# A change to a kernel

A Trainium2 kernel in Tile for eight cores. Each change is traced through the code before it is run; then its result is given, and at the end why.

## The inputs

From the reference program:

~~~python
D_MODEL = 1024
BATCH = 1
SEQ = 1024
DEPTH = 1
PLE_DIM = 256
EPS = 1e-6
NEG = -1e30
GDN_HEADS = 4
GDN_DK = 128
GDN_DV = 128
GDN_CONV = 4
GDN_CHUNK = 64
NSA_HEADS = 8
NSA_GROUPS = 2
NSA_HPG = NSA_HEADS // NSA_GROUPS
NSA_DK = 64
NSA_DV = 64
CMP_LEN = 32
CMP_STRIDE = 16
CMP_HIDDEN = 256
SEL_BLOCK = 64
SEL_TOPN = 16
SEL_QCHUNK = 64
WINDOW = 512
WIN_QBLOCK = 128
FORCED_SCORE = 1e9
D_FF = 2816
FFN_CONV = 3
IN_SPLITS = (
    GDN_HEADS * GDN_DK,
    GDN_HEADS * GDN_DK,
    GDN_HEADS * GDN_DV,
    GDN_HEADS * GDN_DV,
    GDN_HEADS,
    GDN_HEADS,
    NSA_HEADS * NSA_DK,
    NSA_GROUPS * NSA_DK,
    NSA_GROUPS * NSA_DV,
    NSA_GROUPS * NSA_DK,
    NSA_GROUPS * NSA_DV,
    NSA_GROUPS * NSA_DK,
    NSA_GROUPS * NSA_DV,
    NSA_HEADS * 3,
    2 * D_MODEL,
)
D_IN = sum(IN_SPLITS)
kernel_name = 'hybrid_gdn_nsa_convffn_layer'
~~~

The reference program's inputs, by name, type and shape, before any split over the cores:

~~~text
x: bfloat16 [1, 1024, 1024]
p: bfloat16 [1, 1, 1024, 256]
norm_mix_pre: bfloat16 [1, 1024]
w_in: bfloat16 [1, 1024, 5408]
conv_qkv: bfloat16 [1, 4, 1536]
a_log: bfloat16 [1, 4]
dt_bias: bfloat16 [1, 4]
gdn_norm: bfloat16 [1, 128]
cmp_pos_k: bfloat16 [1, 32, 64]
cmp_w1_k: bfloat16 [1, 2048, 256]
cmp_w2_k: bfloat16 [1, 256, 64]
cmp_pos_v: bfloat16 [1, 32, 64]
cmp_w1_v: bfloat16 [1, 2048, 256]
cmp_w2_v: bfloat16 [1, 256, 64]
w_a2d: bfloat16 [1, 512, 1024]
w_b2d: bfloat16 [1, 512, 1024]
w_o: bfloat16 [1, 1024, 1024]
norm_mix_post: bfloat16 [1, 1024]
norm_ffn_pre: bfloat16 [1, 1024]
w_up: bfloat16 [1, 1024, 5632]
conv_ffn: bfloat16 [1, 3, 5632]
conv_ffn_b: bfloat16 [1, 5632]
w_down: bfloat16 [1, 2816, 1024]
norm_ffn_post: bfloat16 [1, 1024]
w_ple: bfloat16 [1, 256, 1024]
w_ple_gate: bfloat16 [1, 1024, 1024]
norm_ple_post: bfloat16 [1, 1024]
~~~

## The kernel

This version passes the check below. Parts that the changes do not touch are left out, as marked.

~~~python
import numpy as np
import ml_dtypes
from concourse import mybir
import concourse.bass as bass
from concourse.libnrt import PhysicalAddress, get_dma_mask_from_physical, logical_to_physical_core_id
F32 = mybir.dt.float32
BF = mybir.dt.bfloat16
A = mybir.ActivationFunctionType
OP = mybir.AluOpType
AX = mybir.AxisListType.X
NEG = -1e30
EPS = 1e-6
O_QA, O_KA, O_VA, O_ZA, O_BA, O_AA, O_QB = 0, 512, 1024, 1536, 2048, 2052, 2056
O_KCM, O_VCM, O_KSL, O_VSL, O_KWI, O_VWI, O_GN, O_GM = 2568, 2696, 2824, 2952, 3080, 3208, 3336, 3360
DBG = None
def input_shard_spec():
    return {}
def _consts():
    bf = ml_dtypes.bfloat16
    p = np.arange(128)[:, None]
    f = np.arange(128)[None, :]
    parts = {}
# ... lines 23 to 65 left out
    aug = np.concatenate([qa, ka, ca], 2).astype(bf)
    return cb, off, cf, aug
def kernel(tc, ins, outs):
    nc = tc.nc
    V, S, G, T, SY = nc.vector, nc.scalar, nc.gpsimd, nc.tensor, nc.sync
# ... lines 71 to 80 left out
    ds = bass.ds
    def dbg(name, ap):
        if DBG is not None:
            DBG(nc, name, ap)
    import contextlib
    seg_es = [contextlib.ExitStack()]
    def seg(set_name):
        seg_es[0].close()
        seg_es[0] = contextlib.ExitStack()
        ld = S.preload_act_table_set(set_name)
        tc.keep_in_program_order(ld)
        seg_es[0].enter_context(tc.issue_after(ld.ins))
    SET_LE, SET_SILU, SET_GELU, SET_TANH = "natural_log_exp_and_others", "silu_and_others", "gelu_apprx_tanh_and_others", "exp_and_others"
    x = ins["x"][0]
    w_in = ins["w_in"][0]
    es = contextlib.ExitStack()
    outer = contextlib.ExitStack()
# ... lines 98 to 102 left out
    def wchunk(shape, pool=None):
        pool = pool or wp
        return pool.tile(shape, BF, tag="wc", name="wc")
    CB = cst.tile([128, cb.shape[1]], BF, name="CB")
    idt = cst.tile([128, 128], BF, name="idt")
    CF = cst.tile([128, 256], F32, name="CF")
    def C(k):
        o, n = off[k]
        return CB[:, o:o + n]
    ident = idt[:]
    def bc(ap, shape):
        return ap.to_broadcast(shape)
    rows0 = cst.tile([32, 128], BF, name="rows0")
    rows1 = cst.tile([64, 128], BF, name="rows1")
    V.memset(rows0[:], 0.0)
    V.memset(rows1[:], 0.0)
    ones_b = cst.tile([128, 128], BF, name="ones_b")
    V.memset(ones_b[:], 1.0)
    epsb = cst.tile([128, 4], F32, name="epsb")
# ... lines 122 to 126 left out
    pv = cst.tile([128, 128], F32, name="pv")
    cw0 = cst.tile([128, 88], F32, name="cw0")
    cw1 = cst.tile([128, 88], F32, name="cw1")
    zm = cst.tile([128, 9], F32, name="zm")
    V.memset(zm[:], 1.0)
    V.memset(zm[:, 0:1], 0.0)
    mhalf = cst.tile([128, 1], F32, name="mhalf")
    V.memset(mhalf[:], -0.5)
    hmask = cst.tile([128, 1], F32, name="hmask")
    V.tensor_copy(hmask[:], zm[:, ds(pid, 1)])
    hfm = cst.tile([128, 1], F32, name="hfm")
    V.tensor_copy(hfm[:], zm[:, ds(half, 1)])
    YAs = keep.tile([128, 10, 130], BF, name="YAs")
    YBs = keep.tile([64, 8, 130], BF, name="YBs")
    YAr = keep.tile([128, 8, 130], BF, name="YAr")
    YA = keep.tile([128, 4, 130], BF, name="YA")
    YB = keep.tile([128, 4, 130], BF, name="YB")
    gT = keep.tile([128, 16, 130], BF, name="gT")
    xres = keep.tile([128, 8, 130], BF, name="xres")
    pT = keep.tile([128, 2, 128], BF, name="pT")
# ... lines 147 to 151 left out
    def pbank(tag, shape=None, dt=F32, bufs=None):
        return ps.tile(shape or [128, 512], dt, tag=tag, bufs=bufs, name="ps_" + tag)
    def pj(shape=None, dt=F32):
        return pbank("pj", shape, dt, 2)
    def pg(shape=None, dt=F32):
        return pbank("pg", shape, dt, 3)
    def pn(shape=None, dt=F32):
        return pbank("pn", shape, dt, 3)
    def b2(name, shape=None):
        return sb.tile(shape or [128, 1024], BF, tag="b2", bufs=4, name=name)
    def g1(name, shape=None, tag="rot", bufs=3):
        return sb.tile(shape or [128, 4, 128], BF, tag=tag, bufs=bufs, name=name)
    def g2(name):
        return g1(name, tag=name, bufs=1)
    seg(SET_LE)
    xh4 = sb.tile([4, 1024], BF, name="xh4")
    SY.dma_start(out=xh4[:], in_=x[ds((half * 512 + 1020) % 1024, 4), :])
    SY.dma_start(out=idt[:], in_=cb_d[:, 0:128])
    row8 = lambda nm: ins[nm][0].rearrange("(k p) -> k p", p=128)
    S.dma_start(out=rows0[0:8, :], in_=row8("norm_mix_pre"))
    cq = ins["conv_qkv"][0]
    for i, o in ((0, 0), (1, 512), (2, 1024)):
        S.dma_start(out=rows0[8 + 4 * i:12 + 4 * i, :], in_=cq[:, ds(gh * 128 + o, 128)])
    xts = []
    for t in range(4):
        xt = sb.tile([128, 1024], BF, tag="b2", bufs=4, name="xt")
# ... lines 178 to 180 left out
    wch = wi.tile([128, 8, 4, 128], BF, name="wch")
    wn = wi.tile([128, 8, 512], BF, name="wn")
    wtn = wi.tile([128, 8, 140], BF, name="wtn")
    wba = wi.tile([128, 8, 2], BF, name="wba")
    xT = wi.tile([128, 8, 516], BF, name="xT")
    xTn = wi.tile([128, 8, 256], BF, name="xTn")
    def wload(eng, dst, start, n):
        eng.dma_start(out=dst, in_=wv[:, :, ds(start, n)])
    wload(SY, wch[:, :, 0, :], gh * 128 + O_KA, 128)
# ... lines 190 to 202 left out
    for r, nm in enumerate(["norm_mix_post", "norm_ffn_pre"]):
        SY.dma_start(out=rows1[8 * r:8 * r + 8, :], in_=row8(nm))
    SY.dma_start(out=rows1[32:33, :], in_=ins["gdn_norm"][:, :])
    adt = sb.tile([128, 2], BF, name="adt")
    SY.dma_start(out=adt[:, 0:1], in_=ins["a_log"][0:1, ds(gh, 1)].partition_broadcast(128).rearrange("p a b -> p (a b)"))
    SY.dma_start(out=adt[:, 1:2], in_=ins["dt_bias"][0:1, ds(gh, 1)].partition_broadcast(128).rearrange("p a b -> p (a b)"))
    SY.dma_start(out=CF[:], in_=cf_d[:, :])
    SY.dma_start(out=CB[:, 128:], in_=cb_d[:, 128:])
    QA = sb.tile([68, 1024], BF, name="QA")
    KS = sb.tile([68, 1024], BF, name="KS")
    KW = sb.tile([68, 1024], BF, name="KW")
    KC = sb.tile([68, 64], BF, name="KC")
    V.memset(KC[:], 0.0)
    av = aug_d[ds(pid, 1), :, :].rearrange("a r n -> (a r) n")
    SY.dma_start(out=QA[64:68, :], in_=av[:, 0:1024])
    SY.dma_start(out=KS[64:68, :], in_=av[:, 1024:2048])
    SY.dma_start(out=KW[64:68, :], in_=av[:, 1024:2048])
    SY.dma_start(out=KC[64:68, :], in_=av[:, 2048:2112])
    posr = sb.tile([32, 128], BF, name="posr")
    SY.dma_start(out=posr[0:16, :], in_=ins["cmp_pos_k"][0].rearrange("(c e) d -> c (e d)", e=2))
    SY.dma_start(out=posr[16:32, :], in_=ins["cmp_pos_v"][0].rearrange("(c e) d -> c (e d)", e=2))
    w2 = sb.tile([128, 2, 2, 64], BF, name="w2")
    SY.dma_start(out=w2[:, 0, :, :], in_=ins["cmp_w2_k"][0].rearrange("(h p) d -> p h d", p=128))
    SY.dma_start(out=w2[:, 1, :, :], in_=ins["cmp_w2_v"][0].rearrange("(h p) d -> p h d", p=128))
    EX = sb.tile([128, 792], BF, name="EX")
    gmw = []
    def gmload(c):
        wt = wchunk([128, 8, 512])
        if c >= 2:
            G.tensor_copy(wt[0:1, 0, 0:1], EX[0:1, 0:1])
        SY.dma_start(out=wt[:], in_=wv[:, :, O_GM + 512 * c:O_GM + 512 * c + 512])
        gmw.append(wt)
# ... lines 235 to 239 left out
    NW = lambda r, k: pv[:, 8 * r + k:8 * r + k + 1]
    ssx = sb.tile([128, 5], F32, name="ssx")
    rx = sb.tile([128, 5], F32, name="rx")
    def xrms(t, xt, n):
        junk = sb.tile([128, 1024], BF, tag="junk", bufs=1, name="junk")
        S.activation(junk[0:n], xt[:], A.Square, accum_out=ssx[0:n, t:t + 1])
        S.activation(rx[0:n, t:t + 1], ssx[0:n, t:t + 1], A.Ln, scale=1.0 / 1024, bias=epsb[0:n, 0:1])
        return S.activation(rx[0:n, t:t + 1], rx[0:n, t:t + 1], A.Exp, scale=-0.5)
    nw0 = bc(pv[:, 64:72].unsqueeze(2), [128, 8, 128])
    xrms(4, xh4, 4)
    xs = sb.tile([128, 1024], BF, tag="xs", bufs=2, name="xs")
# ... lines 251 to 257 left out
    for t in range(4):
        with contextlib.ExitStack() as order:
            if last is not None:
                order.enter_context(tc.issue_after(last.ins))
            last = xrms(t, xts[t], 128)
        dgx = sb.tile([128, 128], BF, tag="dgx", bufs=2, name="dgx")
# ... lines 264 to 276 left out
    xown = sb.tile([128, 1024], BF, tag="xs", bufs=2, name="xown")
    SY.dma_start(out=xown[:], in_=x[ds(blk * 128, 128), :])
    V.tensor_copy(xTn[:], xT[:, :, ds(quart * 256 + 4, 256)])
    def proj(i):
        p = pj()
        for k in range(8):
            T.matmul(p[:], lhsT=wch[:, k, i, :], rhs=xT[:, k, 4:516], start=(k == 0), stop=(k == 7))
        return p
    dg = sb.tile([128, 3, 4, 128], BF, name="dg")
    for i in range(3):
# ... lines 287 to 289 left out
    def gproj(i):
        raw = sb.tile([128, 515], BF, tag="raw", bufs=2, name="raw")
# ... lines 292 to 296 left out
        p = proj(i)
        V.tensor_copy(raw[:, 3:515], p[:])
        q = pg()
        for c in range(4):
            T.matmul(q[:], lhsT=dg[:, i, c, :], rhs=raw[:, c:c + 512], start=(c == 0), stop=(c == 3))
        S.activation(sil[:], q[:], A.Silu)
        return sil
    seg(SET_SILU)
    kT = gproj(0)
    VS = sb.tile([128, 8, 65], BF, name="VS")
    VW = sb.tile([128, 8, 65], BF, name="VW")
    G.memset(VS[:, :, 64:65], 1.0)
    G.memset(VW[:, :, 64:65], 1.0)
    ba = sb.tile([128, 4, 2], F32, name="ba")
    gtr = sb.tile([128, 8, 3], F32, name="gtr")
    pba = pj([128, 4, 2])
    for t in range(4):
        for k in range(8):
            T.matmul(pba[:, t, :], lhsT=xT[:, k, 4 + 128 * t:132 + 128 * t], rhs=wba[:, k, :], start=(k == 0), stop=(k == 7))
    V.tensor_copy(ba[:], pba[:])
    qT = gproj(1)
    vT = gproj(2)
    sz = g1("sz", [128, 512], "sz", 1)
    p = proj(3)
    S.activation(sz[:], p[:], A.Silu)
    seg(SET_LE)
    pt = pg([128, 64], BF)
    T.transpose(pt[:], rows1[:], ident[0:64, 0:64])
    V.tensor_copy(pv[:, 8:64], pt[:, 0:56])
    QX = sb.tile([64, 8, 256], BF, name="QX")
    EXr = wi.tile([128, 8, 792], BF, name="EXr")
    QR = wi.tile([64, 8, 256], BF, name="QR")
    for m in (2, 3, 0, 1):
        p = pj([128, 256])
        for k in range(8):
            T.matmul(p[:], lhsT=wn[:, k, 128 * m:128 * m + 128], rhs=xTn[:, k, :], start=(k == 0), stop=(k == 7))
        if m == 2:
            V.tensor_copy(EX[:, 0:256], p[:])
        elif m == 3:
            for q in range(2):
                for c2 in range(2):
                    V.tensor_copy(EX[64 * c2:64 * c2 + 64, 256 + 128 * q:384 + 128 * q], p[64 * q:64 * q + 64, :].rearrange("p (n c) -> p n c", c=2)[:, :, c2])
        else:
            for j in range(2):
                V.tensor_scalar(QX[:, 2 * m + j, :], p[64 * j:64 * j + 64, :], 0.125, None, op0=OP.mult)
    V.tensor_copy(QX[:, 4:8, :], QX[:, 0:4, :])
    p = pj([128, 2, 140])
    for t in range(2):
        for k in range(8):
            T.matmul(p[:, t, :], lhsT=xTn[:, k, 128 * t:128 * t + 128], rhs=wtn[:, k, :], start=(k == 0), stop=(k == 7))
    V.tensor_copy(EX[:, 512:768].rearrange("p (t f) -> p t f", t=2), p[:, :, 0:128])
    V.tensor_copy(EX[:, 768:792].rearrange("p (t f) -> p t f", t=2), p[:, :, 128:140])
    ALL = [list(range(8))]
    with tc.collective(replica_groups=ALL, shared_outs=[EXr[:], QR[:]], sems=2, stream="kv") as cc:
        r0, r1 = cc.sems
        i0 = cc.remote_dma_broadcast_einops(EXr[:], EX[:], remote_sem=r0, repeat="R p f -> S p R f")
        i1 = cc.remote_dma_broadcast_einops(QR[:], QX[:], remote_sem=r1, rearrange="R p S f -> S p R f")
        cc.wait_inc(r0, i0, acquire=[EXr[:]])
        cc.wait_inc(r1, i1, acquire=[QR[:]])
    w1c = []
    for q in range(2):
        wt = wchunk([128, 16, 256])
        G.tensor_copy(wt[0:1, 0, 0:1], EX[0:1, 0:1])
        SY.dma_start(out=wt[:], in_=ins[("cmp_w1_k", "cmp_w1_v")[q]][0].rearrange("(c p) h -> p c h", p=128))
        w1c.append(wt)
    for c in range(2, 4):
        gmload(c)
    xhal = sb.tile([16, 128], BF, name="xhal")
    SY.dma_start(out=xhal[:], in_=x[ds((blk * 128 + 1022) % 1024, 2), :].rearrange("r (k p) -> (r k) p", p=128))
    pown = sb.tile([128, 256], BF, name="pown")
    SY.dma_start(out=pown[:], in_=ins["p"][0, 0][ds(blk * 128, 128), :])
    crow0 = sb.tile([88, 128], BF, name="crow0")
    crow1 = sb.tile([88, 128], BF, name="crow1")
    cfr = ins["conv_ffn"][0]
    for r in range(2):
        SY.dma_start(out=crow0[44 * r:44 * r + 44, :], in_=cfr[r].rearrange("(i p) -> i p", p=128))
    SY.dma_start(out=crow1[0:44, :], in_=cfr[2].rearrange("(i p) -> i p", p=128))
    SY.dma_start(out=crow1[44:88, :], in_=ins["conv_ffn_b"][0].rearrange("(i p) -> i p", p=128))
    wab = []
    wt = wchunk([128, 4, 1024])
    SY.dma_start(out=wt[:], in_=ins["w_a2d"][0].rearrange("(k p) n -> p k n", p=128))
    wab.append(wt)
    wt = wchunk([128, 4, 1024])
    src = ins["w_b2d"][0].rearrange("(r i1 i0) n -> r i0 i1 n", r=8, i1=4)
    for r in range(8):
        SY.dma_start(out=wt[16 * r:16 * r + 16, :, :], in_=src[r])
    wab.append(wt)
    wo = []
    wo_v = ins["w_o"][0].rearrange("(k p) n -> p k n", p=128)
    for c in range(2):
        wt = wchunk([128, 8, 512])
        SY.dma_start(out=wt[:], in_=wo_v[:, :, 512 * c:512 * c + 512])
        wo.append(wt)
    xTo = sb.tile([128, 8, 130], BF, name="xTo")
    G.tensor_copy(xTo[:], xT[:, :, ds(gh * 128 + 2, 130)])
    for c0 in range(0, 16, 3):
        n = min(3, 16 - c0)
        p = pj([128, 3, 130])
        for ci in range(n):
            c = c0 + ci
            for k in range(8):
                T.matmul(p[:, ci, :], lhsT=gmw[c // 4][:, k, 128 * (c % 4):128 * (c % 4) + 128], rhs=xTo[:, k, :], start=(k == 0), stop=(k == 7))
        gx = sb.tile([128, 512], F32, tag="junk", bufs=1, name="gx")[:, 0:390].rearrange("p (a b) -> p a b", a=3)
        S.activation(gx[:, 0:n, :], p[:, 0:n, :], A.Exp, scale=-1.0)
        G.tensor_scalar(gx[:, 0:n, :], gx[:, 0:n, :], 3e38, None, op0=OP.min)
        S.activation(gx[:, 0:n, :], gx[:, 0:n, :], A.Ln, bias=one1)
        S.activation(gT[:, c0:c0 + n, :], gx[:, 0:n, :], A.Exp, scale=-1.0)
    pt = pj([128, 8, 128], BF)
    for k in range(8):
        T.transpose(pt[:, k, :], xown[:, 128 * k:128 * k + 128], ident)
    V.tensor_copy(xres[:, :, 2:130], pt[:])
    pt = pj([128, 2, 8], BF)
    T.transpose(pt[:].rearrange("p r k -> p (r k)"), xhal[:], ident[0:16, 0:16])
    V.tensor_scalar(xres[:, :, 0:2], pt[:].rearrange("p r k -> p k r"), hmask[:], None, op0=OP.mult)
    pt = pj([128, 2, 128], BF)
    for k in range(2):
        T.transpose(pt[:, k, :], pown[:, 128 * k:128 * k + 128], ident)
    V.tensor_copy(pT[:], pt[:])
    for cr, cw in ((crow0, cw0), (crow1, cw1)):
        pt = pj([128, 88], BF)
        T.transpose(pt[:], cr[:], ident[0:88, 0:88])
        V.tensor_copy(cw[:], pt[:])
    posT = sb.tile([128, 32], F32, name="posT")
    pp = pj([128, 32], BF)
    T.transpose(pp[:], posr[:], ident[0:32, 0:32])
    V.tensor_copy(posT[:], pp[:])
    hp = contextlib.ExitStack()
    hp.enter_context(tc.high_priority(offset=100000))
    NCH = 4
    sc = lambda n, k=NCH: sb.tile([128, k], F32, name=n)
    z2 = sb.tile([128, 2, NCH], F32, name="z2")
    adf = sc("adf", 2)
    V.tensor_copy(adf[:], adt[:])
    V.tensor_scalar(z2[:, 0, :], ba[:, :, 1], adf[:, 1:2], None, op0=OP.add)
    V.tensor_scalar(z2[:, 1, :], ba[:, :, 0], -1.0, None, op0=OP.mult)
    zr = sb.tile([128, 2, NCH], F32, name="zr")
    V.tensor_scalar(zr[:], z2[:], 0.0, None, op0=OP.max)
    za = sb.tile([128, 2, NCH], F32, name="za")
    V.scalar_tensor_tensor(za[:], z2[:], -1.0, z2[:], op0=OP.mult, op1=OP.min)
    S.activation(za[:], za[:], A.Exp)
    S.activation(za[:], za[:], A.Ln, bias=one1)
    V.tensor_add(za[:], za[:], zr[:])
    ea = sc("ea", 1)
    S.activation(ea[:], adf[:, 0:1], A.Exp)
    gg = sc("gg")
    V.tensor_scalar(gg[:], za[:, 0, :], ea[:, 0:1], -1.0, op0=OP.mult, op1=OP.mult)
    pgc = pg([128, 2, NCH])
    T.matmul(pgc[:, 0, :], lhsT=CF[:, 0:128], rhs=gg[:], start=True, stop=True)
    T.matmul(pgc[:, 1, :], lhsT=CF[:, 128:256], rhs=gg[:], start=True, stop=True)
    gc = sb.tile([128, 2, NCH], F32, name="gc")
    V.tensor_copy(gc[:], pgc[:])
    ssq = pg([128, 2, NCH])
    for i, src in ((0, kT), (1, qT)):
        sqt = g1("sqt", [128, 512])
        V.tensor_tensor(sqt[:], src[:], src[:], op=OP.mult)
        for n in range(NCH):
            T.matmul(ssq[:, i, n:n + 1], lhsT=sqt[:, 128 * n:128 * n + 128], rhs=ones_b[:, 0:1], start=True, stop=True)
    lr = sb.tile([128, 2, NCH], F32, name="lr")
    S.activation(lr[:], ssq[:], A.Ln, bias=eps1)
    q3 = sb.tile([128, 3, NCH], F32, name="q3")
    lrk = sc("lrk")
    V.tensor_scalar(lrk[:], lr[:, 0, :], -0.5, None, op0=OP.mult)
    V.tensor_sub(q3[:, 0, :], lrk[:], gc[:, 0, :])
    V.tensor_add(q3[:, 1, :], lrk[:], gc[:, 0, :])
    V.tensor_sub(q3[:, 1, :], q3[:, 1, :], za[:, 1, :])
    V.scalar_tensor_tensor(q3[:, 2, :], lr[:, 1, :], -0.5, gc[:, 0, :], op0=OP.mult, op1=OP.add)
    V.tensor_scalar(q3[:, 2, :], q3[:, 2, :], float(-0.5 * np.log(128.0)), None, op0=OP.add)
    sp = sb.tile([128, 3, 3, NCH], BF, name="sp")
    rem = sb.tile([128, 3, NCH], F32, name="rem")
    V.tensor_copy(sp[:, :, 0, :], q3[:])
    V.tensor_sub(rem[:], q3[:], sp[:, :, 0, :])
    V.tensor_copy(sp[:, :, 1, :], rem[:])
    V.tensor_sub(rem[:], rem[:], sp[:, :, 1, :])
    V.tensor_copy(sp[:, :, 2, :], rem[:])
    prow = pg([12, 3, 128], BF)
    for i in range(3):
        T.transpose(prow[:, i, :], sp[:, i, :, :].rearrange("p a b -> p (a b)"), ident)
    rws = sb.tile([12, 3, 128], BF, name="rws")
    V.tensor_copy(rws[:], prow[:])
    ex = sb.tile([128, 4, NCH], F32, name="ex")
    V.tensor_scalar(ex[:, 0, :], za[:, 1, :], -1.0, None, op0=OP.mult)
    V.tensor_copy(ex[:, 1, :], q3[:, 1, :])
    V.tensor_add(ex[:, 2, :], q3[:, 0, :], gc[:, 1, :])
    V.tensor_copy(ex[:, 3, :], gc[:, 1, :])
    S.activation(ex[:], ex[:], A.Exp)
    sel = C("sel").rearrange("p (n j) -> p n j", n=NCH)[0:12]
    LT, QKT, qd = g2("LT"), g2("QKT"), g2("qd")
    mask4 = lambda k: bc(C(k).unsqueeze(1), [128, 4, 128])
    def decay(row, mask):
        e = pg([128, 4, 128])
        for n in range(4):
            T.matmul(e[:, n, :], lhsT=rws[:, 0, :], rhs=sel[:, n, :], start=True, stop=False)
            T.matmul(e[:, n, :], lhsT=sel[:, n, :], rhs=rws[:, row, :], start=False, stop=False)
            T.matmul(e[:, n, :], lhsT=ident, rhs=C(mask), start=False, stop=True)
        E = g1("E")
        S.activation(E[:], e[:], A.Exp)
        return E
    E1 = decay(1, "LE")
    kk = pg([128, 4, 128])
    for n in range(4):
        kc_ = kT[:, 128 * n:128 * n + 128]
        T.matmul(kk[:, n, :], lhsT=kc_, rhs=kc_, start=True, stop=True)
    V.tensor_tensor(LT[:], kk[:], E1[:], op=OP.mult)
    TT = [None, None]
    TM = [None, None]
    identb = bc(ident.unsqueeze(1), [128, 2, 128])
    identb4 = bc(ident.unsqueeze(1), [128, 4, 128])
    hs = lambda tag: sb.tile([128, 2, 128], BF, tag=tag, name=tag, bufs=2)
# ... lines 505 to 514 left out
            tt = hs("tt%d" % b)
            if l == 0:
                V.tensor_tensor(tt[:], identb, m[:, 2 * b:2 * b + 2, :], op=OP.add)
                TT[b], TM[b] = tt, yn
                continue
            if l < 6:
                ptm = pg([128, 2, 128])
                for n in range(2):
                    T.matmul(ptm[:, n, :], lhsT=TT[b][:, n, :], rhs=yn[:, n, :], start=True, stop=True)
                tm = hs("tm%d" % b)
                S.copy(tm[:], ptm[:])
                TM[b] = tm
            ptt = pg([128, 2, 128])
            for n in range(2):
                T.matmul(ptt[:, n, :], lhsT=yn[:, n, :], rhs=TT[b][:, n, :], start=True, stop=True)
            if b == 0:
                S.copy(tt[:], ptt[:])
            else:
                V.tensor_copy(tt[:], ptt[:])
            TT[b] = tt
    TTn = lambda n: TT[n // 2][:, n % 2, :]
    hp.close()
    gsl = ds(grp * 4, 4)
    v2 = lambda ap: ap.rearrange("p (a b f) -> p a b f", a=2, b=2)
    w2_ = lambda ap: ap.rearrange("p (b a) f -> p a b f", a=2)
    V.tensor_copy(v2(KS[0:64, :]), w2_(EXr[0:64, gsl, 0:256]))
    V.tensor_copy(v2(QA[0:64, :]), w2_(QR[:, gsl, :]))
    V.tensor_copy(v2(KW[0:64, :]), w2_(EXr[64:128, gsl, 0:256]))
    for br, VV in ((0, VS), (1, VW)):
        for a in range(2):
            V.tensor_copy(VV[:, 4 * a:4 * a + 4, 0:64].rearrange("p (b c) f -> p b c f", b=2),
                          EXr[:, ds(grp * 4 + a, 2, step=2), 512:768].rearrange("p b (c f) -> p b c f", c=2)[:, :, :, 64 * br:64 * br + 64])
    gt12 = sb.tile([128, 8, 12], F32, name="gt12")
    for a in range(2):
        V.tensor_copy(gt12[:, 4 * a:4 * a + 4, :].rearrange("p (b c) f -> p b c f", b=2),
                      EXr[:, ds(grp * 4 + a, 2, step=2), 768:792].rearrange("p b (c f) -> p b c f", c=2))
    V.tensor_copy(gtr[:], gt12[:, :, ds((pid % 4) * 3, 3)])
    X1 = b2("X1", [128, 2, 64, 8])
    X2 = b2("X2", [128, 2, 64, 8])
    for X, po_ in ((X1, 0), (X2, 8)):
        for q in range(2):
            for a in range(2):
                G.tensor_tensor(X[:, q, 32 * a:32 * a + 32, :].rearrange("p (b n) c -> p b n c", b=2),
                                EXr[:, ds(grp * 4 + a, 2, step=2), 256 + 128 * q:384 + 128 * q].rearrange("p b (n c) -> p b n c", c=8),
                                bc(posT[:, 16 * q + po_:16 * q + po_ + 8].unsqueeze(1).unsqueeze(1), [128, 2, 16, 8]), op=OP.add)
    phs = pj([128, 4, 64])
    for q in range(2):
        for hd in range(2):
            for c in range(16):
                rhs = X1[:, q, 0:63, c] if c < 8 else X2[:, q, 1:64, c - 8]
                T.matmul(phs[:, 2 * q + hd, 0:63], lhsT=w1c[q][:, c, 128 * hd:128 * hd + 128], rhs=rhs, start=(c == 0), stop=(c == 15))
    hid = sb.tile([128, 4, 64], BF, name="hid")
    GC = 2.0 * 0.7978845608028654
    hx = sb.tile([128, 4, 64], F32, tag="tmp", name="hx", bufs=2)
    hu = sb.tile([128, 4, 64], F32, tag="tmp", name="hu", bufs=2)
    for sl in (slice(0, 4),):
        V.tensor_copy(hx[:, sl, 0:63], phs[:, :, 0:63])
        V.tensor_tensor(hu[:, sl, 0:63], hx[:, sl, 0:63], hx[:, sl, 0:63], op=OP.mult)
        V.tensor_scalar(hu[:, sl, 0:63], hu[:, sl, 0:63], 0.044715, 1.0, op0=OP.mult, op1=OP.add)
        V.tensor_tensor(hu[:, sl, 0:63], hu[:, sl, 0:63], hx[:, sl, 0:63], op=OP.mult)
        V.tensor_scalar(hu[:, sl, 0:63], hu[:, sl, 0:63], -50.0, None, op0=OP.max)
        S.activation(hu[:, sl, 0:63], hu[:, sl, 0:63], A.Exp, scale=-GC)
        S.activation(hu[:, sl, 0:63], hu[:, sl, 0:63], A.Ln, bias=one1)
        S.activation(hu[:, sl, 0:63], hu[:, sl, 0:63], A.Exp, scale=-1.0)
        V.tensor_tensor(hid[:, sl, 0:63], hu[:, sl, 0:63], hx[:, sl, 0:63], op=OP.mult)
    VC = sb.tile([64, 65], BF, name="VC")
    G.memset(VC[:], 0.0)
    pkc = pj([64, 2, 64])
    for hd in range(2):
        T.matmul(pkc[:, 0, 0:63], lhsT=w2[:, 0, hd, :], rhs=hid[:, hd, 0:63], start=(hd == 0), stop=(hd == 1))
    for hd in range(2):
        T.matmul(pkc[0:63, 1, :], lhsT=hid[:, 2 + hd, 0:63], rhs=w2[:, 1, hd, :], start=(hd == 0), stop=(hd == 1))
    V.tensor_copy(KC[0:64, 0:63], pkc[:, 0, 0:63])
    V.tensor_copy(VC[0:63, 0:64], pkc[0:63, 1, :])
    G.memset(VC[:, 64:65], 1.0)
    dbg("KC", KC[:]); dbg("VC", VC[:])
    mp = sb.tile([128, 3, 8, 2], F32, name="mp")
    V.memset(mp[:], -3e38)
    nm = sb.tile([128, 3, 8], BF, name="nm")
    mm = sb.tile([128, 3, 8], F32, name="mm")
    def negmax(br, g_):
        gs = slice(4 * g_, 4 * g_ + 4)
        V.tensor_tensor(mm[:, br, gs], mp[:, br, gs, 0], mp[:, br, gs, 1], op=OP.max)
        V.tensor_scalar(nm[:, br, gs], mm[:, br, gs], -1e29, -1.0, op0=OP.max, op1=OP.mult)
    def pass1(i):
        for br, K in ((1, KS), (2, KW)):
            k0 = 0 if br == 1 else max(0, i - 4)
            tiles = list(range(k0, i + 1))
            for s0 in range(0, len(tiles), 4):
                ts = tiles[s0:s0 + 4]
                p = pn()
                w = 128 * len(ts)
                masks = [(ts.index(i), "GT")] if i in ts else []
                if br == 2 and i - 4 in ts:
                    masks.append((ts.index(i - 4), "LE"))
                T.matmul(p[:, 0:w], lhsT=QA[:, 128 * i:128 * i + 128], rhs=K[:, 128 * ts[0]:128 * ts[0] + w], start=True, stop=not masks)
                for mi, (o, m) in enumerate(masks):
                    T.matmul(p[:, 128 * o:128 * o + 128], lhsT=ident, rhs=C(m), start=False, stop=mi == len(masks) - 1)
                V.reduce_max(mp[:, br, i, s0 // 4:s0 // 4 + 1], p[:, 0:w], axis=AX)
    gt = sb.tile([128, 8, 3], F32, name="gt")
    S.activation(gt[:], gtr[:], A.Exp, scale=-1.0)
    V.tensor_scalar(gt[:], gt[:], 1.0, None, op0=OP.add)
    for i in range(8):
        pass1(i)
        if i == 3:
            negmax(1, 0)
            negmax(2, 0)
    negmax(1, 1)
    negmax(2, 1)
    Wp, KTl, Vp = g2("Wp"), g2("KTl"), g2("Vp")
    pk = pg([128, 4, 128], BF)
    for n in range(4):
        T.transpose(pk[:, n, :], kT[:, 128 * n:128 * n + 128], ident)
    V.tensor_tensor(Wp[:], pk[:], bc(ex[:, 1, :].unsqueeze(2), [128, 4, 128]), op=OP.mult)
    V.tensor_tensor(KTl[:], pk[:], bc(ex[:, 2, :].unsqueeze(2), [128, 4, 128]), op=OP.mult)
    pk = pg([128, 4, 128], BF)
    for n in range(4):
        T.transpose(pk[:, n, :], vT[:, 128 * n:128 * n + 128], ident)
    V.tensor_tensor(Vp[:], pk[:], bc(ex[:, 0, :].unsqueeze(2), [128, 4, 128]), op=OP.mult)
    E2 = decay(2, "LT")
    kq = pg([128, 4, 128])
    for n in range(4):
        T.matmul(kq[:, n, :], lhsT=kT[:, 128 * n:128 * n + 128], rhs=qT[:, 128 * n:128 * n + 128], start=True, stop=True)
    V.tensor_tensor(QKT[:], kq[:], E2[:], op=OP.mult)
    e3 = pg([128, 4, 128])
    for n in range(4):
        T.matmul(e3[:, n, :], lhsT=sel[:, n, :], rhs=rws[:, 2, :], start=True, stop=True)
    E3 = g1("E3")
    S.activation(E3[:], e3[:], A.Exp)
    V.tensor_tensor(qd[:], qT[:].rearrange("p (n j) -> p n j", n=4), E3[:], op=OP.mult)
    Wc, WcT, U0, AT = g2("Wc"), g2("WcT"), g2("U0"), g1("AT", tag="LT", bufs=1)
    p1 = pg([128, 4, 128])
    for n in range(4):
        T.matmul(p1[:, n, :], lhsT=TTn(n), rhs=Wp[:, n, :], start=True, stop=True)
    S.copy(Wc[:], p1[:])
    p2 = pg([128, 4, 128])
    for n in range(4):
        T.matmul(p2[:, n, :], lhsT=TTn(n), rhs=Vp[:, n, :], start=True, stop=True)
    S.copy(U0[:], p2[:])
    p4 = pg([128, 4, 128])
    for n in range(4):
        T.matmul(p4[:, n, :], lhsT=Wc[:, n, :], rhs=KTl[:, n, :], start=True, stop=True)
    S.activation(AT[:], p4[:], A.Copy, scale=-1.0)
    p3 = pg([128, 4, 128])
    for n in range(4):
        T.matmul(p3[:, n, :], lhsT=Wp[:, n, :], rhs=TTn(n), start=True, stop=True)
    S.copy(WcT[:], p3[:])
    def scan(S0b, S0f, n_steps, tag):
        Sb = [S0b]
        f = S0f
        for n in range(n_steps):
            pS = pg([128, 128])
            zero = Sb[n] is None
            T.matmul(pS[:], lhsT=KTl[:, n, :], rhs=U0[:, n, :], start=True, stop=zero)
            if not zero:
                T.matmul(pS[:], lhsT=AT[:, n, :], rhs=Sb[n], start=False, stop=True)
            nb_ = sb.tile([128, 128], BF, name="Sb%s%d" % (tag, n))
            if zero:
                V.tensor_copy(nb_[:], pS[:])
            else:
                V.scalar_tensor_tensor(nb_[:], f, ex[:, 3, n:n + 1], pS[:], op0=OP.mult, op1=OP.add)
            Sb.append(nb_[:])
            if n < n_steps - 1:
                nf = sb.tile([128, 128], F32, tag="Sf", bufs=2, name="Sf")
                if zero:
                    V.tensor_copy(nf[:], pS[:])
                else:
                    V.scalar_tensor_tensor(nf[:], f, ex[:, 3, n:n + 1], pS[:], op0=OP.mult, op1=OP.add)
                f = nf[:]
        return Sb
    Sl = scan(None, None, 4, "l")
    Srv = b2("Srv", [128, 8, 128])
    with tc.collective(replica_groups=ALL, shared_outs=[Srv[:]], sems=1, stream="scan") as cc:
        (recv,) = cc.sems
        inc = cc.remote_dma_broadcast_einops(Srv[:], Sl[4], remote_sem=recv, repeat="R p f -> S p R f")
        cc.wait_inc(recv, inc, acquire=[Srv[:]])
    S0f = sb.tile([128, 128], F32, name="S0f")
    S0b = sb.tile([128, 128], BF, name="S0b")
    sidx = (pid + 7) % 8
    V.tensor_scalar(S0b[:], Srv[:, ds(sidx, 1), :].rearrange("p a b -> p (a b)"), hfm[:], None, op0=OP.mult)
    V.tensor_scalar(S0f[:], Srv[:, ds(sidx, 1), :].rearrange("p a b -> p (a b)"), hfm[:], None, op0=OP.mult)
    Sb = scan(S0b[:], S0f[:], 3, "g")
    U = g1("U")
    oT = g1("oT", [128, 512])
    osq = g1("osq", [128, 512])
    G.memset(YAs[:], 0.0)
    G.memset(YBs[:, 0, 0:2], 0.0)
    pu = pg([128, 4, 128])
    for n in range(4):
        T.matmul(pu[:, n, :], lhsT=WcT[:, n, :], rhs=Sb[n], start=True, stop=True)
    V.tensor_tensor(U[:], U0[:], pu[:], op=OP.subtract)
    po = pg([128, 4, 128])
    for n in range(4):
        T.matmul(po[:, n, :], lhsT=Sb[n], rhs=qd[:, n, :], start=True, stop=False)
        T.matmul(po[:, n, :], lhsT=U[:, n, :], rhs=QKT[:, n, :], start=False, stop=True)
    pof = po[:].rearrange("p a b -> p (a b)")
    S.activation(osq[:], pof, A.Square)
    pss = pg([128, 512])
    T.matmul(pss[:], lhsT=ones_b[:], rhs=osq[:], start=True, stop=True)
    rg = sb.tile([128, 512], F32, name="rg")
    S.activation(rg[:], pss[:], A.Ln, scale=1.0 / 128, bias=eps1)
    S.activation(rg[:], rg[:], A.Exp, scale=-0.5)
    V.scalar_tensor_tensor(oT[:], pof, pv[:, 40:41], sz[:], op0=OP.mult, op1=OP.mult)
    yat = g1("yat")
    V.tensor_tensor(yat[:], oT[:].rearrange("p (s f) -> p s f", s=4), rg[:].rearrange("p (s f) -> p s f", s=4), op=OP.mult)
# ... lines 720 to 724 left out
    acc = sb.tile([128, 8, 64], F32, name="acc")
    yb = sb.tile([128, 8, 64], BF, name="yb")
    den = sb.tile([128, 3, 8], F32, name="den")
    for g_ in range(2):
        for br in (1, 2, 0):
            K = (KC, KS, KW)[br]
            if br == 0 and g_ == 0:
                p = pn()
                T.matmul(p[:], lhsT=ident, rhs=C("mc"), start=True, stop=False)
                for i in range(8):
                    T.matmul(p[:, 64 * i:64 * i + 64], lhsT=QA[:, 128 * i:128 * i + 128], rhs=KC[:], start=False, stop=(i == 7))
                V.reduce_max(mp[:, 0, :, 0], p[:].rearrange("p (i n) -> p i n", n=64), axis=AX)
                negmax(0, 0)
                negmax(0, 1)
            dm = sb.tile([128, 4, 128], BF, tag="dm", name="dm", bufs=3)
# ... lines 740 to 742 left out
            if br == 0:
                p = pn([64, 512])
                T.matmul(p[:], lhsT=K[:], rhs=QA[:, 512 * g_:512 * g_ + 512], start=True, stop=False)
                T.matmul(p[:], lhsT=ident[0:64, 0:64], rhs=C("mct")[0:64, 512 * g_:512 * g_ + 512], start=False, stop=False)
                T.matmul(p[:], lhsT=ones_b[:, 0:64], rhs=dmf, start=False, stop=True)
                P = sb.tile([64, 512], BF, tag="PT", name="PC", bufs=6)
# ... lines 749 to 751 left out
            else:
# ... lines 753 to 760 left out
                for kt, lo, hi in spans:
                    w = 128 * (hi - lo + 1)
                    p = pn()
                    o = 128 * (lo - 4 * g_)
                    T.matmul(p[:, 0:w], lhsT=K[:, 128 * kt:128 * kt + 128], rhs=QA[:, 128 * lo:128 * lo + w], start=True, stop=False)
                    if lo == kt:
                        T.matmul(p[:, 0:128], lhsT=ident, rhs=C("LT"), start=False, stop=False)
# ... lines 768 to 770 left out
                    P = sb.tile([128, 512], BF, tag="PT", name="PT", bufs=6)
# ... lines 772 to 781 left out
            else:
                tmp = sb.tile([128, 4, 64], F32, tag="tmp", name="tmp", bufs=2)
# ... lines 784 to 797 left out
    dbg("YBs", YBs[:])
    with tc.collective(replica_groups=ALL, shared_outs=[YAr[:]], sems=1, stream="ya") as cc:
        (recv,) = cc.sems
        inc = cc.remote_dma_broadcast_einops(YAr[:], YAs[:, 0:8, :], remote_sem=recv, rearrange="R p S f -> S p R f")
# ... lines 802 to 804 left out
    groups = ((0, 3), (3, 3), (6, 2))
    for c0, n in groups:
        p = pn([128, 3, 130])
        for ci in range(n):
            for k in range(4):
                T.matmul(p[:, ci, :], lhsT=wab[0][:, k, 128 * (c0 + ci):128 * (c0 + ci) + 128], rhs=YA[:, k, :], start=(k == 0), stop=(k == 3))
        with tc.issue_after(yb_done.ins):
            V.tensor_tensor(gT[:, c0:c0 + n, :], gT[:, c0:c0 + n, :], p[:, 0:n, :], op=OP.mult)
    with tc.collective(replica_groups=ALL, shared_outs=[YB[:]], sems=1, stream="yb") as cc:
        (recv,) = cc.sems
        inc = cc.remote_dma_broadcast_einops(YB[:], YBs[:], remote_sem=recv, rearrange="R (a b) S f -> S (R b) a f", sizes={"a": 4, "b": 16})
# ... lines 816 to 822 left out
    nq = [0]
    def wchunk2(shape):
        i = nq[0]
        nq[0] += 1
        return wchunk(shape, wp if i < 2 else wq if i < 8 else wz if i < 9 else wp if i < 15 else wq)
    wuv = ins["w_up"][0].rearrange("(k p) (g n) -> p k g n", p=128, g=2)
    wup, wdn, wpg = [], [], []
    wdv = ins["w_down"][0].rearrange("(k p) n -> p k n", p=128)
    wpgv = ins["w_ple_gate"][0].rearrange("(k p) n -> p k n", p=128)
    def gate(wt, src):
        G.tensor_copy(wt, src.rearrange("p (a b) -> p a b", b=1))
    for q, kind in enumerate("uuuuuudduduuduuddggp"):
# ... lines 835 to 855 left out
        else:
            wpl = wchunk2([128, 2, 1024])
            SY.dma_start(out=wpl[:], in_=ins["w_ple"][0].rearrange("(k p) n -> p k n", p=128))
    w3r = pb.tile([128, 1024], BF, name="w3r")
    w4r = pb.tile([128, 1024], BF, name="w4r")
    for wr, nm in ((w3r, "norm_ffn_post"), (w4r, "norm_ple_post")):
        G.tensor_copy(wr[0:1, 0:2], YB[0:1, 0, 0:2])
        SY.dma_start(out=wr[:], in_=ins[nm][0:1, :].partition_broadcast(128).rearrange("p a b -> p (a b)"))
    mx = pb.tile([128, 8, 130], BF, name="mx")
    bank = lambda tag, shape, n: psb.tile(shape, F32, tag=tag, bufs=n, name="psb_" + tag)
    for c0, n in groups:
        p = bank("mm", [128, 3, 130], 3)
        for ci in range(n):
            for k in range(4):
                T.matmul(p[:, ci, :], lhsT=wab[1][:, k, 128 * (c0 + ci):128 * (c0 + ci) + 128], rhs=YB[:, k, :], start=(k == 0), stop=(k == 3))
        m = pb.tile([128, 3, 130], BF, tag="mxt", name="mxt", bufs=3)
        V.tensor_tensor(m[:, 0:n, :], gT[:, 8 + c0:8 + c0 + n, :], p[:, 0:n, :], op=OP.mult)
        V.tensor_tensor(mx[:, c0:c0 + n, :], gT[:, c0:c0 + n, :], m[:, 0:n, :], op=OP.add)
    dbg("mx", mx[:])
    def sumsq_rsqrt(sq, ncol, scale, name):
        p = bank("mm", [128, ncol], 3)
        for k in range(8):
            T.matmul(p[:], lhsT=ones_b[:], rhs=sq[:, k, :], start=(k == 0), stop=(k == 7))
        r = pb.tile([128, ncol], F32, name="r_" + name)
        S.activation(r[:], p[:], A.Ln, scale=scale, bias=eps1)
        rb = pb.tile([128, ncol], BF, name="rb_" + name)
        S.activation(rb[:], r[:], A.Exp, scale=-0.5)
        return rb
    wpb = bank("dn0", [128, 512], 1)
    def warm(rhs, n):
        for _ in range(n):
            T.matmul(wpb[:, 0:130], lhsT=ident[0:rhs.shape[0], :], rhs=rhs, start=True, stop=True)
    sq = pb.tile([128, 8, 130], BF, tag="sq", name="sq", bufs=2)
    mow = pb.tile([128, 8, 130], BF, name="mow")
    nwb = lambda r: bc(pv[:, 8 * r:8 * r + 8].unsqueeze(2), [128, 8, 130])
    for c0, n in groups:
        p = bank("up", [128, 3, 130], 3)
        for ci in range(n):
            c = c0 + ci
            for k in range(8):
                T.matmul(p[:, ci, :], lhsT=wo[c // 4][:, k, 128 * (c % 4):128 * (c % 4) + 128], rhs=mx[:, k, :], start=(k == 0), stop=(k == 7))
        S.activation(sq[:, c0:c0 + n, :], p[:, 0:n, :], A.Square)
        V.tensor_tensor(mow[:, c0:c0 + n, :], p[:, 0:n, :], nwb(1)[:, c0:c0 + n, :], op=OP.mult)
    r1 = sumsq_rsqrt(sq, 130, 1.0 / 1024, "mo")
    warm(sq[:, 7, :], 36)
    h1 = pb.tile([128, 8, 130], BF, name="h1")
    sq2 = pb.tile([128, 8, 130], BF, tag="sq", name="sq2", bufs=2)
    h1w = pb.tile([128, 8, 130], BF, name="h1w")
# ... lines 904 to 914 left out
    for q in range(2):
        sl = slice(4 * q, 4 * q + 4)
        with tc.issue_after(sq_done.ins):
            V.tensor_tensor(h1w[:, sl, :], h1[:, sl, :], nwb(2)[:, sl, :], op=OP.mult)
    hn = pb.tile([128, 8, 130], BF, name="hn")
# ... lines 920 to 923 left out
    ff = pb.tile([128, 22, 128], BF, name="ff")
    h1b = pb.tile([128, 8, 130], BF, tag="sq", name="h1b", bufs=2)
    h1t = pb.tile([128, 1024], BF, name="h1t")
    ptb = lambda: psb.tile([128, 8, 128], BF, tag="mm", bufs=3, name="ptb")
    pd = [bank("dn%d" % j, [128, 512], 1) for j in range(2)]
    for i in range(22):
        halves = []
        for gi in range(2):
# ... lines 932 to 935 left out
            t0 = pb.tile([128, 128], F32, tag="t0", name="t0", bufs=4)
            S.activation(t0[:], p[:, 2:130], A.Identity, scale=cw1[:, ch:ch + 1], bias=cw1[:, 44 + ch:45 + ch])
            t1 = pb.tile([128, 128], F32, tag="t1", name="t1", bufs=4)
            V.scalar_tensor_tensor(t1[:], p[:, 1:129], cw0[:, 44 + ch:45 + ch], t0[:], op0=OP.mult, op1=OP.add)
            t2 = pb.tile([128, 128], F32 if gi == 0 else BF, tag="t2%d" % gi, name="t2", bufs=4)
            V.scalar_tensor_tensor(t2[:], p[:, 0:128], cw0[:, ch:ch + 1], t1[:], op0=OP.mult, op1=OP.add)
            halves.append(t2)
        ge = pb.tile([128, 128], BF, tag="ge", name="ge", bufs=4)
# ... lines 944 to 955 left out
    NP = 4
    PW = 1024 // NP
# ... lines 958 to 967 left out
    jk = pb.tile([128, 8, 130], BF, tag="sq", name="jk", bufs=2)[:].rearrange("p a b -> p (a b)")
    ss = pb.tile([128, 4], F32, name="ss")
    rr = pb.tile([128, 4], F32, name="rr")
    def rsq(c, n, eps):
        G.tensor_scalar(rr[:, 3:4], ss[:, 0:1], eps, None, op0=OP.add)
        for k in range(1, n):
            G.tensor_tensor(rr[:, 3:4], rr[:, 3:4], ss[:, k:k + 1], op=OP.add)
        G.tensor_tensor(rr[:, c:c + 1], rr[:, 3:4], mhalf[:], op=OP.pow)
        return rr[:, c:c + 1]
    pw = pb.tile([128, 1024], F32, tag="pw", name="pw")
    for j in range(2):
# ... lines 979 to 984 left out
    h2b = pb.tile([128, 1024], BF, name="h2b")
    h2T = pb.tile([128, 8, 128], BF, name="h2T")
    pt2 = [psb.tile([128, 4, 128], BF, tag=tg, bufs=3, name="pt2") for tg in ("mm", "up")]
# ... lines 988 to 993 left out
    e = pb.tile([128, 8, 130], F32, tag="tmo", name="e")[:].rearrange("p a b -> p (a b)")
    th = pb.tile([128, 1024], F32, tag="pw", name="th")
# ... lines 996 to 1015 left out
    for k in range(128):
        me = k % 8
        if me:
            src, dst = logical_to_physical_core_id(k), logical_to_physical_core_id(k - me)
            route[k] = (PhysicalAddress.from_phys(dst), get_dma_mask_from_physical(src, dst))
    with tc.collective(replica_groups=ALL, shared_outs=[every[0][:], every[1][:]], sems=NP) as cc:
        for arm in tc.SwitchCoreId([mybir.EngineType.Pool], n=128):
            me = arm.logical % 8
# ... lines 1024 to 1039 left out
~~~

## The check

Each version is built for the chip and then run in the instruction-level simulator with its race detector on. The run must end, and the outputs must be finite and agree with the reference within bounds. A version can fail by a data race, a semaphore race, a deadlock, NaN or inf, wrong values, a read of memory that it has not written, or a refusal by the build. The simulator fills memory that was never written with NaN and refuses most reads of bytes that still belong to an earlier tile. Tile gives a tile its slot at its first write; tiles of one tag take their slots in the order in which the code first writes them, while other ready work may be reordered; a deadlock over slots is found when the kernel is built.

## Change 1, to the kernel above

~~~diff
--- before.py
+++ after.py
@@ -389,7 +389,7 @@
         wo.append(wt)
     xTo = sb.tile([128, 8, 130], BF, name="xTo")
     G.tensor_copy(xTo[:], xT[:, :, ds(gh * 128 + 2, 130)])
-    for c0 in range(0, 16, 3):
+    def gmix(c0):
         n = min(3, 16 - c0)
         p = pj([128, 3, 130])
         for ci in range(n):
@@ -401,6 +401,8 @@
         G.tensor_scalar(gx[:, 0:n, :], gx[:, 0:n, :], 3e38, None, op0=OP.min)
         S.activation(gx[:, 0:n, :], gx[:, 0:n, :], A.Ln, bias=one1)
         S.activation(gT[:, c0:c0 + n, :], gx[:, 0:n, :], A.Exp, scale=-1.0)
+    gmix(0)
+    gmix(3)
     pt = pj([128, 8, 128], BF)
     for k in range(8):
         T.transpose(pt[:, k, :], xown[:, 128 * k:128 * k + 128], ident)
@@ -607,20 +609,24 @@
                 masks = [(ts.index(i), "GT")] if i in ts else []
                 if br == 2 and i - 4 in ts:
                     masks.append((ts.index(i - 4), "LE"))
-                T.matmul(p[:, 0:w], lhsT=QA[:, 128 * i:128 * i + 128], rhs=K[:, 128 * ts[0]:128 * ts[0] + w], start=True, stop=not masks)
+                mi_ = T.matmul(p[:, 0:w], lhsT=QA[:, 128 * i:128 * i + 128], rhs=K[:, 128 * ts[0]:128 * ts[0] + w], start=True, stop=not masks)
                 for mi, (o, m) in enumerate(masks):
                     T.matmul(p[:, 128 * o:128 * o + 128], lhsT=ident, rhs=C(m), start=False, stop=mi == len(masks) - 1)
                 V.reduce_max(mp[:, br, i, s0 // 4:s0 // 4 + 1], p[:, 0:w], axis=AX)
+        return mi_
     gt = sb.tile([128, 8, 3], F32, name="gt")
     S.activation(gt[:], gtr[:], A.Exp, scale=-1.0)
     V.tensor_scalar(gt[:], gt[:], 1.0, None, op0=OP.add)
     for i in range(8):
-        pass1(i)
+        p1_last = pass1(i)
         if i == 3:
             negmax(1, 0)
             negmax(2, 0)
     negmax(1, 1)
     negmax(2, 1)
+    with tc.issue_after(p1_last.ins):
+        for c0 in range(6, 16, 3):
+            gmix(c0)
     Wp, KTl, Vp = g2("Wp"), g2("KTl"), g2("Vp")
     pk = pg([128, 4, 128], BF)
     for n in range(4):
~~~

### Trace

1. The diff, in order.
   - Hunk 1: the loop `for c0 in range(0, 16, 3)` becomes the function `gmix(c0)`. It touches the `pj` PSUM tag, the `junk` tag (one slot), `gT`, `gmw` and `xTo`.
   - Hunk 2: `gmix(0)` and `gmix(3)` run at the old place.
   - Hunk 3: `pass1` keeps its opening matmul as `mi_` and returns it. `p1_last` receives it, and the remaining calls run under `tc.issue_after(p1_last.ins)` after the last `negmax`.
   - No semaphore, shape or tile size is altered.

2. Coverage of `gT`. The early calls give c0=0 (c 0..2) and c0=3 (c 3..5). `range(6, 16, 3)` gives 6, 9, 12, 15; n is 3, 3, 3, and min(3, 1)=1 for the last. Columns 6..8, 9..11, 12..14 and 15 follow. All 16 are written once, as before.

3. Is any `gT` column read before the late writes? The visible readers are `V.tensor_tensor(gT[:, c0:c0 + n, :], ...)` after the `ya` collective and, in the `mx` loop, `gT[:, 8 + c0:...]` and `gT[:, c0:c0 + n, :]`. All are traced later than the late calls, so Tile records a read-after-write on each. Closed by that trace order.

4. Names inside the function. `n`, `p`, `c`, `gx` are local; `gmw`, `xTo`, `gT`, `one1` are closure names, and none is visibly rebound before the late calls. `gmw[c // 4]` needs indices 0 to 3. `gmload(c)` for 2 and 3 is printed above; the calls for 0 and 1 lie in omitted lines, and `gmw[0]` and `gmw[1]` were indexed in the same order already. `xTo` is written whole by `G.tensor_copy(xTo[:], xT[...])` in the long-lived `sb` pool, so closing `wi` does not matter.

5. What is `mi_`? For i=7, br=1 gives tiles 0..7 in two groups; br=2 gives k0=3, tiles 3..7, groups 3..6 and 7. The last `mi_` is the matmul for ts=[7], w=128. A mask matmul follows it, so it is not strictly last. `tiles` is never empty (i=0 gives [0]), so the name is always bound.

6. Does the edge make a cycle? `issue_after` adds an edge only for TensorE instructions in the block, from work traced later to work traced earlier. `p1_last` needs `QA`, `KW` and a `pn` slot; these come from the `kv` exchange, DMAs written earlier and earlier reductions. None needs `gT`. The edge runs forward, so no cycle through the data; the slots are taken in steps 7 to 9. It guards no data; operands keep their own dependencies.

7. `pj` slots, two banks. The new first-write order is gmix 0, 3, then the transposes, `phs`, `pkc`, then gmix 6, 9, 12, 15. gmix 6 needs an older `pj` tile released; `phs` is freed by `V.tensor_copy(hx...)`, `pkc` by the `KC`/`VC` copies. Neither consumer waits on gmix. Each gmix tile is 3·130·4=1560 bytes, within a 2 KiB bank, and is released by its Exp.

8. `junk` slot, one. Each `gx` is released by the Exp into `gT` before the next. The two early ones finish without the late ones. `GpSimd` touches only `gx` in SBUF, so the PSUM rule is kept.

9. `wc` slots. The bufs count is omitted. Could a later weight tile wait on `gmw[1]` for longer? `gmw[1]` covers c 4..7, so its last reader moves to gmix(6); `gmw[2]` and `gmw[3]` are freed later too. If `wo` needs such a slot, its DMA waits for gmix(6), which waits for `pass1`. `pass1` uses `QA`, `KS`, `KW`, loaded by DMAs written earlier and by `EXr`; `w1c`, loaded earlier, feeds `phs`. None of them needs `wo` or later `wc` tiles, whose first readers come after `pass1`. A delay only, no ring.

10. Activation tables. The calls stand under `seg(SET_LE)` in both places, as no printed `seg` lies between. Exp and Ln share `natural_log_exp_and_others`; the Trainium skill's ScalarE page lists both in it. The later change of set cannot precede these activations usefully: `r1` needs `mx`, which needs `gT`, and its Ln also needs this set. Nested `issue_after` already occurs around `xrms`.

11. PSUM flags. Inside one gmix bank, three start/stop groups of eight matmuls run one after another, on disjoint columns, each complete before the next start. The Trainium skill's PSUM page says a start clears bits, not data, so completed columns survive. The bytes are unchanged.

12. Weighing. Nothing reached a failure. The riskiest new access is the late read of `gmw[1]` to `gmw[3]` that holds `wc` slots longer; it closes because `pass1` depends on nothing loaded into those reused slots. The unseen bufs count leaves a small remainder. The forecast is a pass.

Verdict before the run: it passes the check (chance of passing: 88 in 100).

### Result

The version passed the check.

## Why change 1 passed

A near version read memory that it had not written, or went out of bounds:

~~~text
concourse.bass_interp.WorkerFailure: Worker process crashed during simulation: 1 (exit code 1), 2 (exit code 1), 3 (exit code 1), 4 (exit code 1), 5 (exit code 1), 6 (exit code 1), 7 (exit code 1)
Worker 1 raised RuntimeError: Attempt to read data for sbuf tensor nm_1130 (id: 166) accessed memory that's uninitialized
(The other workers' errors are in this exception's `raised`, and on stderr.)
~~~

From that version to this one:

~~~diff
--- before.py
+++ after.py
@@ -620,7 +620,4 @@
     for i in range(8):
         p1_last = pass1(i)
-    with tc.issue_after(p1_last.ins):
-        for c0 in range(6, 16, 3):
-            gmix(c0)
         if i == 3:
             negmax(1, 0)
@@ -628,4 +625,7 @@
     negmax(1, 1)
     negmax(2, 1)
+    with tc.issue_after(p1_last.ins):
+        for c0 in range(6, 16, 3):
+            gmix(c0)
     Wp, KTl, Vp = g2("Wp"), g2("KTl"), g2("Vp")
     pk = pg([128, 4, 128], BF)
~~~

The change inserts the late `gmix` calls beside the `pass1` loop, whose body also holds `if i == 3:` with `negmax(1, 0)` and `negmax(2, 0)`. Here the block stands after `negmax(2, 1)`, so the loop body stays whole: at i=3 columns 0..3 of `nm` are written for branches 1 and 2, and after i=7 columns 4..7 follow.

In the near version, `with tc.issue_after(p1_last.ins):` stands directly after `p1_last = pass1(i)`, at the indentation of `for`. That ends the loop, and `if i == 3:` becomes the tail of the `with` body. It is evaluated once, with i=7, and is false. `negmax` for group 0 of branches 1 and 2 is never emitted, and `nm` has no other printed writer for those columns. `negmax(0, 0)` and `negmax(0, 1)` fill only branch 0. The message reports an uninitialized read of `nm_1130`; the reader is likely the left-out code beside `dm` at `g_` 0, `br` 1.

The deciding rule, from the check and the message: bytes must be written before they are read. The moved `gmix` work itself is sound: `gT` columns 6..15 are traced before their printed readers, and the order edge points back to an already traced matmul.

On a chip. No chip run of this version is shown, and a pass in the simulator leaves that open.

The trace in hindsight. The forecast was right. Step 2 (all 16 columns of `gT` written once), step 3 (printed readers traced later) and step 6 (the edge ties work traced later to a matmul traced earlier) hold, with steps 7 to 9 for the slots. Step 9 leaves out `QR`, from which rows 0..63 of `QA` are copied. What is missing is a check that the two `negmax` calls under `if i == 3:` remain in the loop; step 5 ran i=7 and never set down the i=3 trip or who writes `nm`. Step 9 rested on a left-out `bufs` count and step 4 on left-out `gmload` calls; the clean run settles both doubts for the simulator and the build.

To carry over. When a block is inserted beside a Python loop whose tail holds a conditional on the loop index, check that every statement of the tail still runs per trip and that each slice it writes is written before its readers.
